# Two-layer transformer with differential, gated and banded attention and squared-ReLU MLP

A Trainium2 kernel in raw Bass, and a series of changes to it. Each change is traced through the code, then its result is given.

The kernel runs two transformer layers with activations and weights split into high and low parts, so that the PE forms each product from three matmuls in `product`. The work is cut into `Section` objects (T0, ATT, OUT, FF), and several of them repeat in a `Fori` loop on each engine. PSUM banks 0 and 1 take the T0 products, the score blocks start at bank 2, and banks 6 and 7 serve the attention transposes and PV products in turn, as well as the norm's statistics and broadcast. ACT and DVE empty the banks, Pool computes low parts and powers, and SP and Pool start the DMAs. The order between engines rests on counting semaphores whose targets inside a section mostly come from `sec.at`, that is `base` plus an offset plus the pass index times `per`.

## The inputs

The reference program's inputs, by name, type and shape:

~~~text
x_prompt: float32 [1, 1024, 1024]
x_sample: float32 [1, 64, 1024]
cache_a_k: float32 [1, 1, 256, 4, 128]
cache_a_v: float32 [1, 1, 256, 4, 128]
cache_b_k: float32 [1, 1, 256, 8, 64]
cache_b_v: float32 [1, 1, 256, 8, 64]
cache_b_logf: float32 [1, 1, 256, 8]
cache_c_k: float32 [1, 1, 256, 16, 64]
cache_c_v: float32 [1, 1, 256, 16, 64]
w_in_even: float32 [1, 1024, 3080]
b_forget: float32 [1, 8]
lam_q1: float32 [1, 64]
lam_k1: float32 [1, 64]
lam_q2: float32 [1, 64]
lam_k2: float32 [1, 64]
subln_g: float32 [1, 128]
w_out_even: float32 [1, 1024, 1024]
w_in_odd: float32 [1, 1024, 3072]
rel_bias: float32 [1, 16, 513]
w_out_odd: float32 [1, 1024, 1024]
g_pre_mix: float32 [2, 1024]
g_post_mix: float32 [2, 1024]
g_pre_ffn: float32 [2, 1024]
g_post_ffn: float32 [2, 1024]
w_ffn_up: float32 [2, 1024, 4096]
w_ffn_down: float32 [2, 4096, 1024]
~~~

## The kernel

This version passes the check below. Parts that the changes do not touch are left out, as marked.

~~~python
import concourse.bass as bass
from concourse import mybir
from contextlib import ExitStack, contextmanager
P = 128
D_MODEL, D_FF = 1024, 4096
KT_D = D_MODEL // P
N_PROMPT, N_SAMPLE, N_CACHE = 1024, 64, 256
TOK = N_PROMPT + N_SAMPLE
CHUNKS = [(0, 384), (384, 384), (768, 320)]
GROUPS = 8
FF_GROUPS = 8
KCOLS = N_PROMPT + N_CACHE + N_SAMPLE
QCOLS = TOK + 64
C_BAND = 640
SAMPLE = 8
ORDER = [7, 6, 5, 4, 3, 2, 1, SAMPLE, 0]
S_AT = [24, 18, 12, 8, 4, 0, 0, 0, 0]
NEG = -1e30
EPS = 1e-6
LAM_INIT = 0.2
N_MM = 3 * KT_D
def block_of(kind, b):
    if b == SAMPLE:
        n = N_CACHE + N_SAMPLE
        return N_PROMPT, N_PROMPT, n, {"A": 1024 - 3 * P, "B": N_PROMPT, "C": C_BAND - 3 * P}[kind]
    n = P * (b + 1) if kind != "C" else min(C_BAND, P * (b + 1))
    k0 = P * (b + 1) - n
    return P * b, k0, n, {"A": 1024 - n, "B": k0, "C": C_BAND - n}[kind]
def key_tiles(kind, b):
    _, k0, n, _ = block_of(kind, b)
    first = SAMPLE if b == SAMPLE else k0 // P
    return [(o, min(P, n - o), first + o // P) for o in range(0, n, P)]
class Use:
    def __init__(self, what, block, m, tiles, engine):
        self.what, self.block, self.m, self.tiles, self.engine = what, block, m, tiles, engine
def bank_uses(kind):
    slots = [[] for _ in range(11)]
    for n, t in enumerate(([0, 1, 2], [3, 4, 5, 6], [7, SAMPLE + 2])):
        slots[0].append(Use("V", None, 0, t, "AD"[n % 2]))
    for s in range(1, 11):
        ot = [Use("OT", ORDER[s - 2], 0, [], "A")] if s >= 2 else []
        if s == 10:
            slots[s] += ot
        else:
            b = ORDER[s - 1]
            tiles = key_tiles(kind, b)
            n = 0
            for m in range(1 if kind == "A" else 2):
                for o in range(0, len(tiles), 4):
                    slots[s].append(Use("T", b, m, tiles[o:o + 4], "AD"[n % 2]))
                    n += 1
            slots[s] += ot + [Use("PV", b, 0, tiles, "D")]
    flat = [u for slot in slots for u in slot]
    count = {"A": 0, "D": 0}
    for n, u in enumerate(flat):
        u.n = n
        count[u.engine] += 1
        u.nth = count[u.engine]
        u.bank = n % 2
        u.prev = flat[n - 2] if n >= 2 else None
    return slots, flat, count
USES = {k: bank_uses(k) for k in "ABC"}
class Section:
    def __init__(self, kind, layer, reps, per, units=0, att="", g0=0, proj=False, f=0, last=False, nxt=0):
        self.kind, self.layer, self.reps, self.per = kind, layer, reps, per
        self.units = units
        self.att, self.g0, self.proj = att, g0, proj
        self.f, self.last, self.nxt = f, last, nxt
        self.base, self.unit, self.loaded = {}, 0, 0
    def at(self, i, name, k=0):
        v = self.base.get(name, 0) + k
        return v if self.reps == 1 else i * self.per.get(name, 0) + v
    def end(self, name):
        return self.base.get(name, 0) + self.per.get(name, 0) * self.reps
    def pick(self, i, first, per):
        return first if self.reps == 1 else i * per + first
STAGE = [0, 1, 2, 0]
def stage_loads(units):
    return {f"ld{s}": 16 * sum(STAGE[u] == s for u in units) for s in range(3)}
def add(*counts):
    out = {}
    for c in counts:
        for name, v in c.items():
            out[name] = out.get(name, 0) + v
    return out
FROM_ONE = ("S", "ttr", "xpe", "xA", "xD")
def make_sections():
    out = []
    triple, quad = stage_loads(range(3)), stage_loads(range(4))
    def attention(layer, kind, g0, reps, proj):
        _, flat, count = USES[kind]
        per = dict(qkhi=2, qklo=2, S=18, ttr=18, nm=18, ex=18, ri=9, xpe=len(flat), xA=count["A"], xD=count["D"],
                   bias=16 if kind == "A" else 32, vc=16, kst=16, vst=16)
        if kind == "A":
            per.update(cs=9, comb=9, ms=9, rs=9, on2=9)
        if kind == "C":
            per.update(cm=1)
        if proj:
            per = add(per, dict(D=9, evA=9, whi=3, wlo=3, kc=16, ost=16), triple)
        else:
            per = add(per, dict(whi=1, wlo=1, ld0=16, os0=64, os1=48, ohi=8, olo=8))
        out.append(Section("ATT", layer, reps, per, units=3 * proj, att=kind, g0=g0, proj=proj))
    for layer in (0, 1):
        n = 4 if layer == 0 else 3
        out.append(Section("T0", layer, 1, add(dict(D=3 * n, evA=3 * n, whi=3, wlo=3, kc=16), triple), units=n))
        if layer == 0:
            attention(0, "A", 0, 4, True)
            attention(0, "B", 4, 3, True)
            attention(0, "B", 7, 1, False)
        else:
            attention(1, "C", 8, 7, True)
            attention(1, "C", 15, 1, False)
        out.append(Section("OUT", layer, 1, add(dict(D=24, evA=24, whi=8, wlo=8), quad, quad), units=8))
        for f, reps in ((0, 1), (1, FF_GROUPS - 2), (FF_GROUPS - 1, 1)):
            last = f == FF_GROUPS - 1
            nxt = 4 if not last else 3 if layer == 0 else 0
            per = add(dict(D=36, evA=12, evD=24, uhi=12, um=12, uu=12, whi=4 + nxt, wlo=4 + nxt), quad, stage_loads(range(nxt)))
            out.append(Section("FF", layer, reps, per, units=8, f=f, last=last, nxt=nxt))
    base, unit, loaded = add(dict(whi=4, wlo=4), quad, {name: 1 for name in FROM_ONE}), 0, 4
    for s in out:
        s.base, s.unit, s.loaded = dict(base), unit, loaded
        unit += s.reps * s.units
        loaded += s.reps * s.per["wlo"]
        base = add(base, {name: v * s.reps for name, v in s.per.items()})
    assert base["wlo"] == unit == loaded
    return out, base, unit
SECTIONS, TOTALS, UNITS = make_sections()
def section(kind, layer, last=False):
    return next(s for s in SECTIONS if s.kind == kind and s.layer == layer and (not last or s.last))
NORMS = {0: dict(pre=("pre_mix", 0)), 1: dict(post=("post_mix", 0), pre=("pre_ffn", 0)),
         2: dict(post=("post_ffn", 0), pre=("pre_mix", 1)), 3: dict(post=("post_mix", 1), pre=("pre_ffn", 1)),
         4: dict(post=("post_ffn", 1))}
JOBS = [(n, c, part) for n in range(5) for c in range(3) for part in ("post", "pre") if part in NORMS[n]]
GAINS = [(which, layer) for which in ("pre_mix", "post_mix", "pre_ffn", "post_ffn") for layer in (0, 1)]
def nth_of(n, c, part):
    return [j for j in JOBS if j[2] == part].index((n, c, part))
PLAN = {
# ... lines 138 to 142 left out
LAST_TICK = 4 * 2 + 6
def norm_pieces(engine, n, tick):
    return [(c, what) for c in range(3) for at, what in PLAN[engine]
            if 4 * c + at == tick and what.split("_")[0] in NORMS[n]]
NORM_ON = 9
def build_program(nc, x_in, w_in, gains_in, subg_in, bf_in, lam_in, kcache, vcache, logf_cache, alibi, rel_bias,
                  ident_in, identb_in, tri_in, y_out, k_out, v_out, logf_out, vband_out):
    f32, f32r, bf16 = mybir.dt.float32, mybir.dt.float32r, mybir.dt.bfloat16
    ALU, ACT, AX = mybir.AluOpType, mybir.ActivationFunctionType, mybir.AxisListType
    ctx = ExitStack()
    with ctx:
        spot = [-(-nc.sbuf_base // 32) * 32]
        def place(name, offset, shape, dt=f32, size=4):
            for n in shape[1:]:
                size *= n
            assert offset + size <= nc.sbuf_usable_end, (name, offset, size)
            return nc.alloc_sbuf_tensor_at(name, shape, dt, offset=offset), offset + -(-size // 32) * 32
        def own(name, shape, dt=f32, size=4):
            t, spot[0] = place(name, spot[0], shape, dt, size)
            return t
        XH, XL = own("XH", [P, 8 * TOK], f32r), own("XL", [P, 8 * TOK], f32r)
        WH = [own(f"WH{s}", [P, 8 * P], f32r) for s in range(4)]
        WL = [own(f"WL{s}", [P, 8 * P], f32r) for s in range(4)]
        WS = [own(f"WS{s}", [P, 8 * P]) for s in range(3)]
        ident, ones = own("ident", [P, P]), own("ones", [P, P])
        identb, trib = own("identb", [P, P], bf16, 2), own("trib", [P, P], bf16, 2)
        G = own("G", [P, 8 * KT_D])
        subg, bF, nlam = own("subg", [P, 1]), own("bF", [8, 1]), own("nlam", [P, 1])
        halfpow = own("halfpow", [P, 3])
        ST, RS = own("ST", [P, 3]), own("RS", [P, 3])
        M, NM, L, RI = (own(n, [P, 4]) for n in ("M", "NM", "L", "RI"))
        CS, MS, RSO = (own(n, [P, 2]) for n in ("CS", "MS", "RSO"))
        hold = own("hold", [P, 1])
        r, xb = spot[0], 8 * TOK * 4
        XRES, _ = place("XRES", r, [P, 8 * TOK])
        U, _ = place("U", r, [P, 8 * TOK], f32r)
# ... lines 179 to 183 left out
        TS, _ = place("TS", z2, [P, 2, 384])
# ... lines 185 to 210 left out
        x_scr = [nc.dram_tensor(f"x_scr{n}", (P, 8 * TOK), f32).ap() for n in range(3)]
        o_scr = nc.dram_tensor("o_scr", (GROUPS, P, TOK), f32).ap()
        nc_scr = nc.dram_tensor("nc_scr", (8, KCOLS), f32).ap()
        rel_t = nc.dram_tensor("rel_scr", (16, 768), f32)
        toep_scr = nc.dram_tensor("toep_scr", (16, P, C_BAND), f32).ap()
        ps = ctx.enter_context(nc.psum_tensor("ps", [P, 8, 512], f32))
        def semaphore(name):
            return ctx.enter_context(nc.semaphore("s_" + name))
# ... lines 219 to 226 left out
        sem = {n: semaphore(n) for n in names}
        sem.update({n: semaphore(n) for n in (
            "xl0 xl1 xl2 xst0 xst1 xst2 "
            "sq red ps sta st pw dg rb xs xuD xuP hs hh hlD hlP az").split()})
        sem.update({n: semaphore(n) for n in "const pad ones fabs fexp flog fl flogf fscan fst lamdot lamexp lam rbias rel rels toep vb".split()})
        block = ctx.enter_context(nc.Block())
        def wait(eng, name, value):
            if not isinstance(value, int) or value > 0:
                eng.wait_ge(sem[name], value)
        @contextmanager
        def runs(eng, sec):
            if sec.reps == 1:
                yield None
            else:
                with eng.Fori(0, sec.reps, 1) as i:
                    yield i
        def ct(buf, c, k, n=1):
            o, w = CHUNKS[c]
            return buf[:, 8 * o + k * w:8 * o + (k + n) * w]
        def gain(which, k):
            j = KT_D * GAINS.index(which) + k
            return G[:, j:j + 1]
        def norms_over(eng, first_attention):
            n = 0 if first_attention.layer == 0 else 2
            for name in ("hh", "hlD", "hlP"):
                wait(eng, name, nth_of(n, 2, "pre") + 1)
            for c in range(3):
                wait(eng, f"xst{c}", 16 * n)
            wait(eng, "fst", 48)
# ... lines 256 to 268 left out
        def _(sp):
            def load_unit(sec, i, k, u, prev):
                n = sec.pick(i, sec.loaded + k, sec.per["wlo"])
                wait(sp, "wlo", sec.pick(i, sec.loaded + k - prev + 1, sec.per["wlo"]))
                sp.dma_start(WS[STAGE[u]][:, :], w_in[n, :, :]).then_inc(sem[f"ld{STAGE[u]}"], 16)
            def load_quad(sec, i, k, units=4):
                for u in range(units):
                    load_unit(sec, i, k + u, u, (1, 4, 4, 3)[u])
# ... lines 277 to 288 left out
            for sec in SECTIONS:
# ... lines 290 to 304 left out
                elif sec.kind == "ATT":
# ... lines 306 to 308 left out
                    with runs(sp, sec) as i:
# ... lines 310 to 326 left out
                        if sec.proj:
# ... lines 328 to 334 left out
                            sp.wait_ge(sem["xA"], sec.at(i, "xA", sec.per["xA"]))
                            sp.dma_start(o_scr[sec.pick(i, sec.g0 % GROUPS, 1), :, :], OT[:, :]).then_inc(sem["ost"], 16)
                        else:
                            load_unit(sec, i, 0, 3, 3)
                            for o in range(7):
# ... lines 340 to 342 left out
                                elif o == 1:
                                    sp.wait_ge(sem["vst"], sec.at(i, "vst", 16))
                                    sp.wait_ge(sem["xpe"], sec.at(i, "xpe", 3))
                                else:
                                    sp.wait_ge(sem["olo"], sec.at(i, "olo", o - 1))
# ... lines 348 to 363 left out
        def _(pool):
            def lo_unit(sec, i, k, u):
                pool.wait_ge(sem["whi"], sec.pick(i, sec.loaded + k + 1, sec.per["wlo"]))
                pool.tensor_tensor(WL[u][:, :], WS[STAGE[u]][:, :], WH[u][:, :].bitcast(f32), ALU.subtract)\
                    .then_inc(sem["wlo"], 1)
            def norm(n, c, what):
                o, w = CHUNKS[c]
                cols = slice(8 * o, 8 * (o + w))
                if what == "post_load" and n in (2, 4):
                    pool.wait_ge(sem["D"], section("FF", n // 2 - 1, True).at(None, "D", 12 + 8 * (c + 1)))
                    pool.wait_ge(sem[f"xst{c}"], 16 * (n - 1))
                    pool.dma_start(ct(XRES, c, 0, 8), x_scr[n - 2][:, cols]).then_inc(sem[f"xl{c}"], 16)
                elif what in ("post_pow", "pre_pow"):
                    j = JOBS.index((n, c, what[:-4]))
                    pool.wait_ge(sem["st"], j + 1)
                    full = w // P
                    ins = pool.tensor_tensor(RS[:, 0:full], ST[:, 0:full], halfpow[:, 0:full], ALU.pow)
                    if w % P:
                        h = w % P
                        ins = pool.tensor_tensor(RS[0:h, full:full + 1], ST[0:h, full:full + 1], halfpow[0:h, 0:1], ALU.pow)
                    ins.then_inc(sem["pw"], 1)
                elif what == "post_x":
                    j = nth_of(n, c, "post")
                    pool.wait_ge(sem["xs"], j + 1)
                    pool.wait_ge(sem[f"xl{c}"], 16 * (n + 1))
                    pool.tensor_tensor(ct(XRES, c, 5, 3), ct(XRES, c, 5, 3), ct(ACC, c, 5, 3), ALU.add).then_inc(sem["xuP"], 1)
                    pool.wait_ge(sem["xuP"], j + 1)
                    pool.wait_ge(sem["xuD"], j + 1)
                    dst = y_out if n == 4 else x_scr[n - 1]
                    pool.dma_start(dst[:, cols], ct(XRES, c, 0, 8)).then_inc(sem[f"xst{c}"], 16)
                elif what == "pre_lo":
                    j = nth_of(n, c, "pre")
                    pool.wait_ge(sem["hh"], j + 1)
                    pool.tensor_tensor(ct(XL, c, 4, 4), ct(ACC, c, 4, 4), ct(XH, c, 4, 4).bitcast(f32), ALU.subtract)\
                        .then_inc(sem["hlP"], 1)
                    if n in (1, 3):
                        pool.wait_ge(sem["hlP"], j + 1)
                        pool.wait_ge(sem["hlD"], j + 1)
                        pool.memset(ct(ACC, c, 0, 8), 0.0).then_inc(sem["az"], 1)
            def norm_at(n, tick):
                for c, what in norm_pieces("pool", n, tick):
                    norm(n, c, what)
            first = Section("START", 0, 1, dict(wlo=4))
            for c, (o, w) in enumerate(CHUNKS):
                pool.dma_start(ct(XRES, c, 0, 8), x_in[:, 8 * o:8 * (o + w)]).then_inc(sem[f"xl{c}"], 16)
            pool.memset(ones[:, :], 1.0).then_inc(sem["ones"], 1)
            pool.memset(halfpow[:, :], -0.5).then_inc(sem["ones"], 1)
            pool.wait_ge(sem["ones"], 2)
            lo_unit(first, None, 0, 0)
            for c in range(3):
                norm(0, c, "pre_pow")
                norm(0, c, "pre_lo")
                if c == 0:
                    for u in (1, 2, 3):
                        lo_unit(first, None, u, u)
            for sec in SECTIONS:
# ... lines 420 to 431 left out
                        def rstd(k):
                            q = k % 2
                            pool.wait_ge(sem["ms"], sec.at(i, "ms", k + 1))
                            pool.tensor_tensor(RSO[:, q:q + 1], MS[:, q:q + 1], halfpow[:, 0:1], ALU.pow)\
                                .then_inc(sem["rs"], 1)
# ... lines 437 to 479 left out
        def _(act):
            def hi_unit(sec, i, k, u, uses, release):
                st = STAGE[u]
                act.wait_ge(sem[f"ld{st}"], sec.at(i, f"ld{st}", 16 * uses))
                wait(act, "D", release)
                act.copy(WH[u][:, :], WS[st][:, :]).then_inc(sem["whi"], 1)
            def norm(n, c, what):
                w = CHUNKS[c][1]
                if what in ("post_sq", "pre_sq"):
                    part = what[:-3]
                    j = JOBS.index((n, c, part))
                    if part == "pre":
                        if n == 0:
                            act.wait_ge(sem[f"xl{c}"], 16)
                        else:
                            act.wait_ge(sem["xuD"], nth_of(n, c, "post") + 1)
                            act.wait_ge(sem["xuP"], nth_of(n, c, "post") + 1)
                    elif n in (1, 3):
                        act.wait_ge(sem["evA"], section("OUT", n // 2).at(None, "evA", 12 + 4 * (c + 1)))
                    else:
                        act.wait_ge(sem["evD"], section("FF", n // 2 - 1, True).at(None, "evD", 8 * (c + 1)))
                    for h in range(2):
                        wait(act, "red", 2 * j + h)
                        act.activation(SQ[:, 0:4 * w], ct(ACC if part == "post" else XRES, c, 4 * h, 4), ACT.Square)\
                            .then_inc(sem["sq"], 1)
                elif what == "pre_hi":
                    act.wait_ge(sem["hs"], nth_of(n, c, "pre") + 1)
                    act.copy(ct(XH, c, 0, 8), ct(ACC, c, 0, 8)).then_inc(sem["hh"], 1)
            def norm_at(n, tick):
                for c, what in norm_pieces("act", n, tick):
                    norm(n, c, what)
            def empty_qkv(s, bank):
                c, u = s // 3, s % 3
                t0, w = CHUNKS[c]
                if u == 0:
                    act.activation(QT[:, t0:t0 + w], bank[:, 0:w], ACT.Copy, scale=0.125).then_inc(sem["evA"], 1)
                elif u == 1 and c < 2:
                    act.copy(KT[:, t0:t0 + w], bank[:, 0:w]).then_inc(sem["evA"], 1)
                elif u == 1:
                    act.copy(KT[:, t0:N_PROMPT], bank[:, 0:N_PROMPT - t0])
                    act.copy(KT[:, N_PROMPT + N_CACHE:], bank[:, N_PROMPT - t0:w]).then_inc(sem["evA"], 1)
                else:
                    act.copy(VT[:, t0:t0 + w], bank[:, 0:w]).then_inc(sem["evA"], 1)
            first = Section("START", 0, 1, {})
            act.nop().then_inc(sem["xA"], 1)
            for u in range(3):
                hi_unit(first, None, u, u, 1, 0)
            for c in range(3):
                norm(0, c, "pre_sq")
                norm(0, c, "pre_hi")
                if c == 0:
                    hi_unit(first, None, 3, 3, 2, 0)
            act.wait_ge(sem["rbias"], 16)
            act.copy(RB1[:, 383:767], RB0[:, 129:513][:, ::-1]).then_inc(sem["rel"], 1)
            act.copy(RB1[:, 767:768], RB0[:, 128:129]).then_inc(sem["rel"], 1)
            act.copy(RB1[:, 0:383], RB0[:, 512:513].to_broadcast([16, 383])).then_inc(sem["rel"], 1)
            act.wait_ge(sem["const"], 96)
            act.wait_ge(sem["rels"], 16)
            for sec in SECTIONS:
                if sec.kind == "T0":
# ... lines 540 to 546 left out
                    if sec.layer == 0:
                        for c, (t0, w) in enumerate(CHUNKS):
                            act.wait_ge(sem["D"], 10 + c)
                            act.activation(ZF[:, t0:t0 + w], ps[0:8, (9 + c) % 2, 0:w], ACT.Identity, bias=bF[:, 0:1])\
                                .then_inc(sem["evA"], 1)
                        act.wait_ge(sem["lamdot"], 2)
                        act.activation(LP[:, :], LP[:, :], ACT.Exp).then_inc(sem["lamexp"], 1)
# ... lines 554 to 557 left out
                elif sec.kind == "ATT":
# ... lines 559 to 562 left out
                    with runs(act, sec) as i:
                        def empty(use):
                            act.wait_ge(sem["xpe"], sec.at(i, "xpe", use.n + 1))
                            bank = ps[:, 6 + use.bank, :]
                            if use.what == "OT":
                                q0 = block_of(kind, use.block)[0]
                                w = N_SAMPLE if use.block == SAMPLE else P
                                if kind == "A":
                                    act.activation(OT[:, q0:q0 + w], bank[:, 0:w], ACT.Copy, scale=subg[:, 0:1]).then_inc(sem["xA"], 1)
                                else:
                                    act.copy(OT[:, q0:q0 + w], bank[:, 0:w]).then_inc(sem["xA"], 1)
                                return
                            for dst, src in transposed(use, bank):
                                ins = act.copy(dst, src)
                            ins.then_inc(sem["xA"], 1)
                        def exps(s, m):
                            n, q = block_of(kind, ORDER[s])[2], 2 * (s % 2) + m
                            act.wait_ge(sem["nm"], sec.at(i, "nm", 2 * s + m + 1))
                            act.activation(PR[:, s % 2, m, 0:n], PR[:, s % 2, m, 0:n], ACT.Exp, bias=NM[:, q:q + 1],
                                           accum_out=L[:, q:q + 1]).then_inc(sem["ex"], 1)
                        def empty_dense(s):
                            u = s % 3
                            act.wait_ge(sem["D"], sec.at(i, "D", s + 1))
                            if u == 0:
                                act.wait_ge(sem["qklo"], sec.at(i, "qklo", 1))
                            elif u == 1:
                                act.wait_ge(sem["qklo"], sec.at(i, "qklo", 2))
                                act.wait_ge(sem["kst"], sec.at(i, "kst", 16))
                            else:
                                act.wait_ge(sem["vst"], sec.at(i, "vst", 16))
                                act.wait_ge(sem["xpe"], sec.at(i, "xpe", 3))
                            empty_qkv(s, ps[:, s % 2, :])
                        def output_hi(o):
                            if o < 7:
                                act.wait_ge(sem[f"os{o % 2}"], sec.at(i, f"os{o % 2}", 16 * (o // 2 + 1)))
                            else:
                                act.wait_ge(sem["xA"], sec.at(i, "xA", sec.per["xA"]))
                            act.wait_ge(sem["D"], sec.at(i, "D"))
                            src = (QT, VT)[o % 2] if o < 7 else OT
                            for c, (t0, w) in enumerate(CHUNKS):
                                ins = act.copy(ct(XH, c, o), src[:, t0:t0 + w])
                            ins.then_inc(sem["ohi"], 1)
# ... lines 605 to 647 left out
                else:
                    with runs(act, sec) as i:
                        for t in range(12):
# ... lines 651 to 653 left out
                            if t >= 2 or sec.base.get("um", 0):
                                act.wait_ge(sem["um"], sec.at(i, "um", t - 1))
                            act.activation(TU[:, t % 2, 0:w], ps[:, t % 6, 0:w], ACT.Relu).then_inc(sem["evA"], 1)
                            act.wait_ge(sem["evA"], sec.at(i, "evA", t + 1))
                            if sec.f == 0:
                                act.wait_ge(sem[f"xst{c}"], 16 * (1 + 2 * sec.layer))
# ... lines 660 to 675 left out
        def _(dve):
            def norm(n, c, what):
                part, step = what.split("_")
                w = CHUNKS[c][1]
                j = JOBS.index((n, c, "pre" if step == "lo" else part))
                if step == "red":
                    wait(dve, "sta", j)
                    for h, buf in enumerate((PSa, PSb)):
                        dve.wait_ge(sem["sq"], 2 * j + h + 1)
                        dve.tensor_reduce(buf[:, 0:w], SQ[:, 0:4 * w].rearrange("p (k w) -> p w k", k=4), AX.X, ALU.add)\
                            .then_inc(sem["red"], 1)
                    dve.wait_ge(sem["red"], 2 * j + 2)
                    dve.tensor_tensor(PSa[:, 0:w], PSa[:, 0:w], PSb[:, 0:w], ALU.add).then_inc(sem["ps"], 1)
                elif step == "diag":
                    full, h = w // P, w % P
                    dve.wait_ge(sem["sta"], j + 1)
                    wait(dve, "pw", j)
                    ins = dve.tensor_scalar(ST[:, 0:full], ps[:, 6, 0:full], 1.0 / D_MODEL, EPS, ALU.mult, ALU.add)
                    if h:
                        ins = dve.tensor_scalar(ST[0:h, full:full + 1], ps[0:h, 6, full:full + 1], 1.0 / D_MODEL, EPS, ALU.mult, ALU.add)
                    ins.then_inc(sem["st"], 1)
                    dve.wait_ge(sem["pw"], j + 1)
                    wait(dve, "rb", j)
                    for q in range(full + (h > 0)):
                        v = P if q < full else h
                        ins = dve.tensor_scalar(DG[0:v, q * P:q * P + v], ident[0:v, 0:v], RS[0:v, q:q + 1], None, ALU.mult)
                    ins.then_inc(sem["dg"], 1)
                elif step in ("x", "h"):
                    src = ACC if step == "x" else XRES
                    dve.wait_ge(sem["rb"], j + 1)
                    if step == "h" and n:
                        dve.wait_ge(sem["xuP"], nth_of(n, c, "post") + 1)
                        dve.wait_ge(sem["xuD"], nth_of(n, c, "post") + 1)
                    for k in range(KT_D):
                        ins = dve.scalar_tensor_tensor(out=ct(ACC, c, k), in0=ct(src, c, k), scalar=gain(NORMS[n][part], k),
                                                       in1=ps[:, 7, 0:w], op0=ALU.mult, op1=ALU.mult)
                    if step == "h":
                        ins.then_inc(sem["hs"], 1)
                    else:
                        ins.then_inc(sem["xs"], 1)
                        dve.wait_ge(sem["xs"], nth_of(n, c, "post") + 1)
                        dve.wait_ge(sem[f"xl{c}"], 16 * (n + 1))
                        dve.tensor_tensor(ct(XRES, c, 0, 5), ct(XRES, c, 0, 5), ct(ACC, c, 0, 5), ALU.add).then_inc(sem["xuD"], 1)
                elif step == "lo":
                    dve.wait_ge(sem["hh"], nth_of(n, c, "pre") + 1)
                    dve.tensor_tensor(ct(XL, c, 0, 4), ct(ACC, c, 0, 4), ct(XH, c, 0, 4).bitcast(f32), ALU.subtract)\
                        .then_inc(sem["hlD"], 1)
            def norm_at(n, tick):
                for c, what in norm_pieces("dve", n, tick):
                    norm(n, c, what)
            for name in ("ttr", "xD"):
                dve.nop().then_inc(sem[name], 1)
            dve.wait_ge(sem["const"], 96)
            dve.tensor_scalar(subg[:, :], subg[:, :], 1.0 - LAM_INIT, None, ALU.mult).then_inc(sem["lam"], 1)
            for c in range(3):
                for what in ("pre_red", "pre_diag", "pre_h", "pre_lo"):
                    norm(0, c, what)
            for sec in SECTIONS:
                if sec.kind == "T0" and sec.layer == 0:
                    dve.wait_ge(sem["fl"], 80)
                    for k in range(2):
                        dve.tensor_tensor_reduce(out=LQ[:, 2 * k, :], in0=LQ[:, 2 * k, :], in1=LQ[:, 2 * k + 1, :],
                                                 scale=1.0, scalar=0.0, op0=ALU.mult, op1=ALU.add,
                                                 accum_out=LP[:, k:k + 1]).then_inc(sem["lamdot"], 1)
                    dve.wait_ge(sem["evA"], 12)
                    dve.scalar_tensor_tensor(out=FA[:, 0:TOK], in0=ZF[:, 0:TOK], scalar=-1.0, in1=ZF[:, 0:TOK],
                                             op0=ALU.mult, op1=ALU.max).then_inc(sem["fabs"], 1)
# ... lines 743 to 745 left out
                    dve.wait_ge(sem["lam"], 2)
                    dve.tensor_scalar(nlam[:, :], nlam[:, :], -LAM_INIT, None, ALU.add).then_inc(sem["lam"], 1)
                    dve.wait_ge(sem["flog"], 1)
                    for t0, t1, to in ((0, N_PROMPT, 0), (N_PROMPT, TOK, N_PROMPT + N_CACHE)):
# ... lines 750 to 759 left out
                elif sec.kind == "ATT":
# ... lines 761 to 765 left out
                    with runs(dve, sec) as i:
                        def scores(s, m):
                            _, _, n, b0 = block_of(kind, ORDER[s])
                            q = 2 * (s % 2) + m
                            dve.wait_ge(sem["S"], sec.at(i, "S", 2 * s + m + 1))
                            dve.memset(hold[:, :], 0.0)
                            dve.tensor_tensor_reduce(
                                out=PR[:, s % 2, m, 0:n], in0=ps[:, 2 + 2 * m:4 + 2 * m, :].rearrange("p b n -> p (b n)")[:, 0:n],
                                in1=BIAS[:, 0 if kind == "A" else m, b0:b0 + n], scale=1.0, scalar=-3.0e38,
                                op0=ALU.add, op1=ALU.max, accum_out=M[:, q:q + 1]).then_inc(sem["ttr"], 1)
                            dve.wait_ge(sem["ttr"], sec.at(i, "ttr", 2 * s + m + 1))
                            dve.tensor_scalar(NM[:, q:q + 1], M[:, q:q + 1], -1.0, None, ALU.mult).then_inc(sem["nm"], 1)
                        def set_free(s):
                            if s < 2:
                                wait(dve, "xpe", sec.at(i, "xpe"))
                            else:
                                last = [use for use in USES[kind][1] if use.what == "T" and use.block == ORDER[s - 2]][-1]
                                dve.wait_ge(sem["xpe"], sec.at(i, "xpe", last.n + 1))
                        def empty(use, s):
                            dve.wait_ge(sem["xpe"], sec.at(i, "xpe", use.n + 1))
                            bank = ps[:, 6 + use.bank, :]
                            if use.what != "PV":
                                for dst, src in transposed(use, bank):
                                    ins = dve.tensor_copy(dst, src)
                                ins.then_inc(sem["xD"], 1)
                                return
                            k, q = s - 1, 2 * ((s - 1) % 2)
                            dve.wait_ge(sem["ri"], sec.at(i, "ri", k + 1))
                            if kind != "A":
                                dve.tensor_scalar(ON[:, 0:64], bank[:, 0:64], RI[:, q:q + 1], None, ALU.mult)
                                dve.tensor_scalar(ON[:, 64:P], bank[:, 64:P], RI[:, q + 1:q + 2], None, ALU.mult).then_inc(sem["xD"], 1)
                                return
                            dve.tensor_scalar(ON[:, :], bank[:, 0:P], RI[:, q:q + 1], None, ALU.mult).then_inc(sem["xD"], 1)
# ... lines 799 to 812 left out
                        def normed(k):
                            dve.wait_ge(sem["rs"], sec.at(i, "rs", k + 1))
                            dve.tensor_scalar(ON[:, :], ON[:, :], RSO[:, k % 2:k % 2 + 1], None, ALU.mult).then_inc(sem["on2"], 1)
# ... lines 816 to 850 left out
                elif sec.kind == "FF":
                    with runs(dve, sec) as i:
                        for t in range(12):
                            c, u = t // 4, t % 4
                            w = CHUNKS[c][1]
                            dve.wait_ge(sem["evA"], sec.at(i, "evA", t + 1))
                            dve.tensor_tensor(TS[:, t % 2, 0:w], TU[:, t % 2, 0:w], TU[:, t % 2, 0:w], ALU.mult).then_inc(sem["um"], 1)
                            dve.wait_ge(sem["um"], sec.at(i, "um", t + 1))
# ... lines 859 to 863 left out
                        for t in range(12):
                            c, u = t // 4, t % 4
                            w = CHUNKS[c][1]
                            for v in (2 * t, 2 * t + 1):
# ... lines 868 to 872 left out
                                acc = ct(ACC, c, 2 * u + v % 2)
                                dve.tensor_tensor(acc, ps[:, v % 6, 0:w], acc, ALU.add).then_inc(sem["evD"], 1)
                            if sec.last:
                                norm_at(2 + 2 * sec.layer, t - 3)
# ... lines 877 to 880 left out
        def _(pe):
            def norm(n, c, what):
                part, step = what.split("_")
                w, j = CHUNKS[c][1], JOBS.index((n, c, part))
                if step == "stat":
                    pe.wait_ge(sem["ps"], j + 1)
                    wait(pe, "st", j)
                    for q in range(-(-w // P)):
                        v = min(P, w - q * P)
                        ins = pe.matmul(ps[0:v, 6, q:q + 1], PSa[:, q * P:q * P + v], ones[:, 0:1], start=True, stop=True)
                    ins.then_inc(sem["sta"], 1)
                else:
                    pe.wait_ge(sem["dg"], j + 1)
                    if j:
                        pn, pc, pp = JOBS[j - 1]
                        pe.wait_ge(sem["xs" if pp == "post" else "hs"], nth_of(pn, pc, pp) + 1)
                    for q in range(-(-w // P)):
                        v = min(P, w - q * P)
                        ins = pe.matmul(ps[:, 7, q * P:q * P + v], ones[0:v, :], DG[0:v, q * P:q * P + v], start=True, stop=True)
                    ins.then_inc(sem["rb"], 1)
            def norm_at(n, tick):
                for c, what in norm_pieces("pe", n, tick):
                    norm(n, c, what)
            def product(bank, w, c, slot, k, m, src, tiles, lo):
                t, p = m // 3, m % 3
                wt = (WH, WH, WL)[p][slot][:, (k + t) * P:(k + t + 1) * P]
                xt = ct((src, lo[0], src)[p], c, t + (0, lo[1], 0)[p])
                return pe.matmul(bank[:, 0:w], wt, xt, start=m == 0, stop=m == 3 * tiles - 1, skip_group_check=False)
            def step(bank, c, slot):
                for m in range(N_MM):
                    ins = product(bank, CHUNKS[c][1], c, slot, 0, m, XH, KT_D, (XL, 0))
                ins.then_inc(sem["D"], 1)
            def weights(sec, i, u):
                per = {"ATT": 3, "FF": 8}.get(sec.kind, 0)
                pe.wait_ge(sem["wlo"], sec.pick(i, sec.unit + u + 1, per))
            def h_ready(n, c):
                pe.wait_ge(sem["hlD"], nth_of(n, c, "pre") + 1)
                pe.wait_ge(sem["hlP"], nth_of(n, c, "pre") + 1)
            for name in ("S", "xpe"):
                pe.nop().then_inc(sem[name], 1)
            pe.wait_ge(sem["ones"], 2)
            for c in range(3):
                norm(0, c, "pre_stat")
                norm(0, c, "pre_bc")
            for sec in SECTIONS:
                if sec.kind == "T0":
                    for s in range(3 * sec.units):
                        c, u = (s // 3, s % 3) if s < 9 else (s - 9, 3)
                        if s >= 2:
                            pe.wait_ge(sem["evA"], sec.at(None, "evA", s - 1))
                        else:
                            wait(pe, "evD", sec.at(None, "evD", s - 5))
                        if c == 0:
                            weights(sec, None, u)
                        if u == 0:
                            h_ready(2 * sec.layer, c)
                        step(ps[:, s % 2, :], c, u)
                        if sec.layer == 1:
                            norm_at(2, NORM_ON + s)
                elif sec.kind == "ATT":
                    kind = sec.att
                    if sec.g0 % GROUPS == 0:
                        pe.wait_ge(sem["pad"], 2 * (sec.layer + 1))
                        pe.wait_ge(sem["hs"], nth_of(2 * sec.layer, 2, "pre") + 1)
                    with runs(pe, sec) as i:
                        def scores(s, m):
                            q0, k0, n, _ = block_of(kind, ORDER[s])
                            wait(pe, "ttr", sec.at(i, "ttr", 2 * (s - 1) + m + 1 if s else 0))
                            if s == 0:
                                pe.wait_ge(sem["qklo"], sec.at(i, "qklo", 2))
                            rows = slice(64 * m, 64 * m + 64)
# ... lines 952 to 962 left out
                        def use_bank(use, s):
                            if use.prev is None:
                                wait(pe, "xA", sec.at(i, "xA"))
                                wait(pe, "xD", sec.at(i, "xD"))
                            else:
                                name = "x" + use.prev.engine
                                pe.wait_ge(sem[name], sec.at(i, name, use.prev.nth))
                            bank = ps[:, 6 + use.bank, :]
                            if use.what == "V":
                                pe.wait_ge(sem["evA"], sec.at(i, "evA"))
                                for k, t in enumerate(use.tiles):
                                    t0, v = (t * P, P) if t < 8 else (N_PROMPT, N_SAMPLE)
# ... lines 975 to 983 left out
                            elif use.what == "OT":
# ... lines 985 to 987 left out
                                else:
                                    pv = [v for v in USES[kind][1] if v.what == "PV" and v.block == use.block][0]
                                    pe.wait_ge(sem["xD"], sec.at(i, "xD", pv.nth))
                                ins = pe.transpose(bank[:, 0:P], ON[:, :], ident[:, :])
                            else:
# ... lines 993 to 998 left out
                                for m in range(1 if kind == "A" else 2):
                                    f = slice(0, P) if kind == "A" else slice(64 * m, 64 * m + 64)
                                    for n, (o, v, t) in enumerate(use.tiles):
                                        ins = pe.matmul(bank[:, f], PT[0:v, m, o // P, :], V[0:v, t, f],
                                                        start=n == 0, stop=n == len(use.tiles) - 1)
                            ins.then_inc(sem["xpe"], 1)
                        for s in range(11):
                            uses = USES[kind][0][s]
# ... lines 1007 to 1075 left out
def kernel(**inputs):
# ... lines 1077 to 1081 left out
    def feature_major(x):
        t = x.T.reshape(KT_D, P, TOK).transpose(1, 0, 2)
        return np.concatenate([t[:, :, o:o + w].reshape(P, -1) for o, w in CHUNKS], axis=1)
    def unit(w):
        return w.reshape(KT_D, P, P).transpose(1, 0, 2).reshape(1, P, KT_D * P)
    def columns(w, c0):
        return unit(w[:, c0:c0 + P])
    def mlp_units(up, down):
        out = []
        for f in range(FF_GROUPS):
            out += [columns(up, (4 * f + u) * P) for u in range(4)]
            d = down[4 * P * f:4 * P * (f + 1)].reshape(4, P, 4, 2, P)
            out += [d[:, :, u].transpose(1, 2, 0, 3).reshape(1, P, -1) for u in range(4)]
        return out
# ... lines 1096 to 1108 left out
    def k_tiles(cache, n):
        return cache.reshape(N_CACHE, n, P).transpose(1, 2, 0)
    def v_tiles(cache, n):
        return cache.reshape(2, P, n, P).transpose(2, 1, 0, 3)
# ... lines 1113 to 1127 left out
    for name, v in arrays.items():
        arrays[name] = v = np.ascontiguousarray(v)
        args[name] = nc.dram_tensor(name, v.shape, mybir.dt.from_np(v.dtype), kind="ExternalInput").ap()
    for name, shape in outputs.items():
        args[name] = nc.dram_tensor(name, shape, mybir.dt.float32, kind="ExternalOutput").ap()
# ... lines 1133 to 1137 left out
    def rows(t, heads):
        n = t.shape[2]
        return t.transpose(2, 0, 1).reshape(1, 1, n, heads, -1)
# ... lines 1141 to 1151 left out
~~~

## The check

Each version is built for the chip and then run in the instruction-level simulator with its race detector on. The run must end, and the outputs must be finite and agree with the reference within bounds. A version can fail by a data race (a PSUM bank conflict among them), a semaphore race, a deadlock, NaN or inf, wrong values, a read of memory that it has not written, or a refusal by the build. The simulator fills memory that was never written with NaN and refuses most reads of bytes that still belong to an earlier tile.

## Change 1, to the kernel above

~~~diff
--- before.py
+++ after.py
@@ -891,12 +891,9 @@
                     ins.then_inc(sem["sta"], 1)
                 else:
                     pe.wait_ge(sem["dg"], j + 1)
-                    if j:
-                        pn, pc, pp = JOBS[j - 1]
-                        pe.wait_ge(sem["xs" if pp == "post" else "hs"], nth_of(pn, pc, pp) + 1)
                     for q in range(-(-w // P)):
                         v = min(P, w - q * P)
-                        ins = pe.matmul(ps[:, 7, q * P:q * P + v], ones[0:v, :], DG[0:v, q * P:q * P + v], start=True, stop=True)
+                        ins = pe.matmul(ps[:, 6 + j % 2, q * P:q * P + v], ones[0:v, :], DG[0:v, q * P:q * P + v], start=True, stop=True)
                     ins.then_inc(sem["rb"], 1)
             def norm_at(n, tick):
                 for c, what in norm_pieces("pe", n, tick):
@@ -906,10 +903,14 @@
                 wt = (WH, WH, WL)[p][slot][:, (k + t) * P:(k + t + 1) * P]
                 xt = ct((src, lo[0], src)[p], c, t + (0, lo[1], 0)[p])
                 return pe.matmul(bank[:, 0:w], wt, xt, start=m == 0, stop=m == 3 * tiles - 1, skip_group_check=False)
-            def step(bank, c, slot):
+            def step(bank, c, slot, n=None, tick=None):
                 for m in range(N_MM):
+                    if n is not None and m == N_MM // 2:
+                        norm_at(n, tick - 0.5)
                     ins = product(bank, CHUNKS[c][1], c, slot, 0, m, XH, KT_D, (XL, 0))
                 ins.then_inc(sem["D"], 1)
+                if n is not None:
+                    norm_at(n, tick)
             def weights(sec, i, u):
                 per = {"ATT": 3, "FF": 8}.get(sec.kind, 0)
                 pe.wait_ge(sem["wlo"], sec.pick(i, sec.unit + u + 1, per))
@@ -919,9 +920,9 @@
             for name in ("S", "xpe"):
                 pe.nop().then_inc(sem[name], 1)
             pe.wait_ge(sem["ones"], 2)
-            for c in range(3):
-                norm(0, c, "pre_stat")
-                norm(0, c, "pre_bc")
+            norm(0, 0, "pre_stat")
+            norm(0, 0, "pre_bc")
+            norm(0, 1, "pre_stat")
             for sec in SECTIONS:
                 if sec.kind == "T0":
                     for s in range(3 * sec.units):
@@ -934,9 +935,12 @@
                             weights(sec, None, u)
                         if u == 0:
                             h_ready(2 * sec.layer, c)
-                        step(ps[:, s % 2, :], c, u)
                         if sec.layer == 1:
-                            norm_at(2, NORM_ON + s)
+                            step(ps[:, s % 2, :], c, u, 2, NORM_ON + s)
+                        else:
+                            step(ps[:, s % 2, :], c, u)
+                        if sec.layer == 0 and s < 3:
+                            norm(0, *((1, "pre_bc"), (2, "pre_stat"), (2, "pre_bc"))[s])
                 elif sec.kind == "ATT":
                     kind = sec.att
                     if sec.g0 % GROUPS == 0:
~~~

The change sends the PE's norm broadcast to bank `6 + j % 2` instead of bank 7, drops its wait on `xs` or `hs`, and moves norm pieces into `step` and between the first products. Two things are to be checked: whether `ps[:, 7, 0:w]`, as the DVE's `norm` reads it, holds job `j`'s broadcast, and whether every write to banks 6 and 7 follows the last read of what it replaces.

`JOBS[0]` is `(0, 0, "pre")`, so its broadcast has j = 0 and goes to `ps[:, 6 + j % 2, ...]`, bank 6; then `rb` is 1. The DVE's `pre_h` of that job waits for `rb` 1 and reads `in1=ps[:, 7, 0:w]` with w = 384. Up to there the PE has written only bank 6. Bank 7 is first written by job 1, behind `dg` 2, which the DVE raises after this read; `step` uses banks 0 and 1, behind `hlD` 1. Job 0 therefore multiplies by 384 columns that nothing has written.

Job 0's write to bank 6 waits for `dg` 1, after the DVE's statistics read raised `st`. Job 1's write waits for `dg` 2, behind job 0's `pre_h` in a strict FIFO queue (the Trainium skill, "PSUM — Partial Sum Buffer"). These opening writes are ordered.

A second fault is a circle: at s = 2 the PE waits for `evA` 1, ACT first needs `hs` 3, the DVE `rb` 3, and that broadcast follows step 2. Job 0's read precedes even step 0.

Verdict: it reads memory that it has not written, or goes out of bounds.

Result: the version read memory that it had not written, or went out of bounds.

~~~text
RuntimeError: Attempt to read data for psum tensor ps (id: 1) accessed memory that's uninitialized
~~~

## Change 2, to the kernel above

~~~diff
--- before.py
+++ after.py
@@ -60,13 +60,12 @@
         u.prev = flat[n - 2] if n >= 2 else None
     return slots, flat, count
 USES = {k: bank_uses(k) for k in "ABC"}
+def find(kind, what, block):
+    return [u for u in USES[kind][1] if u.what == what and u.block == block]
 class Section:
-    def __init__(self, kind, layer, reps, per, units=0, att="", g0=0, proj=False, f=0, last=False, nxt=0):
+    def __init__(self, kind, layer, reps, per, **more):
         self.kind, self.layer, self.reps, self.per = kind, layer, reps, per
-        self.units = units
-        self.att, self.g0, self.proj = att, g0, proj
-        self.f, self.last, self.nxt = f, last, nxt
-        self.base, self.unit, self.loaded = {}, 0, 0
+        self.__dict__.update(more)
     def at(self, i, name, k=0):
         v = self.base.get(name, 0) + k
         return v if self.reps == 1 else i * self.per.get(name, 0) + v
@@ -83,7 +82,6 @@
         for name, v in c.items():
             out[name] = out.get(name, 0) + v
     return out
-FROM_ONE = ("S", "ttr", "xpe", "xA", "xD")
 def make_sections():
     out = []
     triple, quad = stage_loads(range(3)), stage_loads(range(4))
@@ -99,7 +97,7 @@
             per = add(per, dict(D=9, evA=9, whi=3, wlo=3, kc=16, ost=16), triple)
         else:
             per = add(per, dict(whi=1, wlo=1, ld0=16, os0=64, os1=48, ohi=8, olo=8))
-        out.append(Section("ATT", layer, reps, per, units=3 * proj, att=kind, g0=g0, proj=proj))
+        out.append(Section("ATT", layer, reps, per, att=kind, g0=g0, proj=proj))
     for layer in (0, 1):
         n = 4 if layer == 0 else 3
         out.append(Section("T0", layer, 1, add(dict(D=3 * n, evA=3 * n, whi=3, wlo=3, kc=16), triple), units=n))
@@ -110,16 +108,16 @@
         else:
             attention(1, "C", 8, 7, True)
             attention(1, "C", 15, 1, False)
-        out.append(Section("OUT", layer, 1, add(dict(D=24, evA=24, whi=8, wlo=8), quad, quad), units=8))
+        out.append(Section("OUT", layer, 1, add(dict(D=24, evA=24, whi=8, wlo=8), quad, quad)))
         for f, reps in ((0, 1), (1, FF_GROUPS - 2), (FF_GROUPS - 1, 1)):
             last = f == FF_GROUPS - 1
             nxt = 4 if not last else 3 if layer == 0 else 0
             per = add(dict(D=36, evA=12, evD=24, uhi=12, um=12, uu=12, whi=4 + nxt, wlo=4 + nxt), quad, stage_loads(range(nxt)))
-            out.append(Section("FF", layer, reps, per, units=8, f=f, last=last, nxt=nxt))
-    base, unit, loaded = add(dict(whi=4, wlo=4), quad, {name: 1 for name in FROM_ONE}), 0, 4
+            out.append(Section("FF", layer, reps, per, f=f, last=last, nxt=nxt))
+    base, unit, loaded = add(dict(whi=4, wlo=4), quad), 0, 4
     for s in out:
         s.base, s.unit, s.loaded = dict(base), unit, loaded
-        unit += s.reps * s.units
+        unit += s.reps * {"T0": getattr(s, "units", 0), "ATT": 3 * getattr(s, "proj", 0), "OUT": 8, "FF": 8}[s.kind]
         loaded += s.reps * s.per["wlo"]
         base = add(base, {name: v * s.reps for name, v in s.per.items()})
     assert base["wlo"] == unit == loaded
@@ -404,6 +402,7 @@
                 for c, what in norm_pieces("pool", n, tick):
                     norm(n, c, what)
             first = Section("START", 0, 1, dict(wlo=4))
+            first.loaded = 0
             for c, (o, w) in enumerate(CHUNKS):
                 pool.dma_start(ct(XRES, c, 0, 8), x_in[:, 8 * o:8 * (o + w)]).then_inc(sem[f"xl{c}"], 16)
             pool.memset(ones[:, :], 1.0).then_inc(sem["ones"], 1)
@@ -521,7 +520,7 @@
                 else:
                     act.copy(VT[:, t0:t0 + w], bank[:, 0:w]).then_inc(sem["evA"], 1)
             first = Section("START", 0, 1, {})
-            act.nop().then_inc(sem["xA"], 1)
+            first.base = {}
             for u in range(3):
                 hi_unit(first, None, u, u, 1, 0)
             for c in range(3):
@@ -916,8 +915,6 @@
             def h_ready(n, c):
                 pe.wait_ge(sem["hlD"], nth_of(n, c, "pre") + 1)
                 pe.wait_ge(sem["hlP"], nth_of(n, c, "pre") + 1)
-            for name in ("S", "xpe"):
-                pe.nop().then_inc(sem[name], 1)
             pe.wait_ge(sem["ones"], 2)
             for c in range(3):
                 norm(0, c, "pre_stat")
~~~

The change drops `FROM_ONE` from the starting counts, removes the opening `nop` increments of `xA`, `S` and `xpe`, and lets `Section` set only the attributes it is given. Two things are to be checked: whether every `Section` attribute is set wherever it is read, and whether the waits on `ttr` and `xD` count from the value those semaphores hold when the first attention section starts.

The loop in `make_sections` sets `base`, `unit` and `loaded` on every section. T0 is given `units`, ATT `att`, `g0` and `proj`, FF `f`, `last` and `nxt`; `section` reads `s.last` only after the kind test, for "FF". The START objects get `loaded = 0` and `base = {}`, which `lo_unit` and `hi_unit` read. Every printed read finds its attribute.

`base` now starts `ttr` and `xD` at 0, but the DVE keeps `for name in ("ttr", "xD"):` with its `nop` increments, so both hold 1. In `scores(0, 0)` of pass 0 the wait after the reduce asks `ttr` for 1, which the `nop` has supplied. The `tensor_scalar` into `NM` then reads `M` unordered against the reduce's `accum_out`. The Trainium skill ("VectorE: DVE Perf Modes") states that the DVE's drain does not make such a same-engine read safe.

`xD` has the same surplus: `flat[3]` waits for `xD` 1 before reusing bank 7. That T use needs block 7's exponentials, which `exps` forms after `nm`, so `M` is met first.

Verdict: it fails with a data race.

Result: the version failed with a data race.

~~~text
RaceCondition: Single-core race (core 0)
READ(M_73) without proper synchronization with prior op WRITE(M_73) which is DVE instruction #67, but this READ is only synchronized with DVE instructions through #64.
Prior Instruction I-3676 : DVE TENSOR_TENSOR_REDUCE_ADD_MAX out=[dt.float32@PR_99_set:[[4096, 128], [1, 1024]], dt.float32@M_73_set:[[4, 128], [1, 1]]] in=[dt.float32@ps_set+1024:[[4096, 128], [1, 1024]], dt.float32@BIAS_98_set:[[2688, 128], [1, 1024]], -300000000000000000000000000000000000000, 1] isa_opcode=174 verify=True op_name=TENSOR_TENSOR_REDUCE_ADD_MAX rd1_en=True subdim=0 shape=CustomDveShape.TTSS imm2=0.0 row=2 perf_max=0 stateful=False 
[cut]
~~~

## Change 3, to the kernel above

~~~diff
--- before.py
+++ after.py
@@ -60,13 +60,12 @@
         u.prev = flat[n - 2] if n >= 2 else None
     return slots, flat, count
 USES = {k: bank_uses(k) for k in "ABC"}
+def find(kind, what, block):
+    return [u for u in USES[kind][1] if u.what == what and u.block == block]
 class Section:
-    def __init__(self, kind, layer, reps, per, units=0, att="", g0=0, proj=False, f=0, last=False, nxt=0):
+    def __init__(self, kind, layer, reps, per, **more):
         self.kind, self.layer, self.reps, self.per = kind, layer, reps, per
-        self.units = units
-        self.att, self.g0, self.proj = att, g0, proj
-        self.f, self.last, self.nxt = f, last, nxt
-        self.base, self.unit, self.loaded = {}, 0, 0
+        self.__dict__.update(more)
     def at(self, i, name, k=0):
         v = self.base.get(name, 0) + k
         return v if self.reps == 1 else i * self.per.get(name, 0) + v
@@ -83,7 +82,6 @@
         for name, v in c.items():
             out[name] = out.get(name, 0) + v
     return out
-FROM_ONE = ("S", "ttr", "xpe", "xA", "xD")
 def make_sections():
     out = []
     triple, quad = stage_loads(range(3)), stage_loads(range(4))
@@ -99,7 +97,7 @@
             per = add(per, dict(D=9, evA=9, whi=3, wlo=3, kc=16, ost=16), triple)
         else:
             per = add(per, dict(whi=1, wlo=1, ld0=16, os0=64, os1=48, ohi=8, olo=8))
-        out.append(Section("ATT", layer, reps, per, units=3 * proj, att=kind, g0=g0, proj=proj))
+        out.append(Section("ATT", layer, reps, per, att=kind, g0=g0, proj=proj))
     for layer in (0, 1):
         n = 4 if layer == 0 else 3
         out.append(Section("T0", layer, 1, add(dict(D=3 * n, evA=3 * n, whi=3, wlo=3, kc=16), triple), units=n))
@@ -110,16 +108,16 @@
         else:
             attention(1, "C", 8, 7, True)
             attention(1, "C", 15, 1, False)
-        out.append(Section("OUT", layer, 1, add(dict(D=24, evA=24, whi=8, wlo=8), quad, quad), units=8))
+        out.append(Section("OUT", layer, 1, add(dict(D=24, evA=24, whi=8, wlo=8), quad, quad)))
         for f, reps in ((0, 1), (1, FF_GROUPS - 2), (FF_GROUPS - 1, 1)):
             last = f == FF_GROUPS - 1
             nxt = 4 if not last else 3 if layer == 0 else 0
             per = add(dict(D=36, evA=12, evD=24, uhi=12, um=12, uu=12, whi=4 + nxt, wlo=4 + nxt), quad, stage_loads(range(nxt)))
-            out.append(Section("FF", layer, reps, per, units=8, f=f, last=last, nxt=nxt))
-    base, unit, loaded = add(dict(whi=4, wlo=4), quad, {name: 1 for name in FROM_ONE}), 0, 4
+            out.append(Section("FF", layer, reps, per, f=f, last=last, nxt=nxt))
+    base, unit, loaded = add(dict(whi=4, wlo=4), quad), 0, 4
     for s in out:
         s.base, s.unit, s.loaded = dict(base), unit, loaded
-        unit += s.reps * s.units
+        unit += s.reps * {"T0": getattr(s, "units", 0), "ATT": 3 * getattr(s, "proj", 0), "OUT": 8, "FF": 8}[s.kind]
         loaded += s.reps * s.per["wlo"]
         base = add(base, {name: v * s.reps for name, v in s.per.items()})
     assert base["wlo"] == unit == loaded
@@ -404,6 +402,7 @@
                 for c, what in norm_pieces("pool", n, tick):
                     norm(n, c, what)
             first = Section("START", 0, 1, dict(wlo=4))
+            first.loaded = 0
             for c, (o, w) in enumerate(CHUNKS):
                 pool.dma_start(ct(XRES, c, 0, 8), x_in[:, 8 * o:8 * (o + w)]).then_inc(sem[f"xl{c}"], 16)
             pool.memset(ones[:, :], 1.0).then_inc(sem["ones"], 1)
@@ -521,7 +520,7 @@
                 else:
                     act.copy(VT[:, t0:t0 + w], bank[:, 0:w]).then_inc(sem["evA"], 1)
             first = Section("START", 0, 1, {})
-            act.nop().then_inc(sem["xA"], 1)
+            first.base = {}
             for u in range(3):
                 hi_unit(first, None, u, u, 1, 0)
             for c in range(3):
@@ -723,8 +722,6 @@
             def norm_at(n, tick):
                 for c, what in norm_pieces("dve", n, tick):
                     norm(n, c, what)
-            for name in ("ttr", "xD"):
-                dve.nop().then_inc(sem[name], 1)
             dve.wait_ge(sem["const"], 96)
             dve.tensor_scalar(subg[:, :], subg[:, :], 1.0 - LAM_INIT, None, ALU.mult).then_inc(sem["lam"], 1)
             for c in range(3):
@@ -916,8 +913,6 @@
             def h_ready(n, c):
                 pe.wait_ge(sem["hlD"], nth_of(n, c, "pre") + 1)
                 pe.wait_ge(sem["hlP"], nth_of(n, c, "pre") + 1)
-            for name in ("S", "xpe"):
-                pe.nop().then_inc(sem[name], 1)
             pe.wait_ge(sem["ones"], 2)
             for c in range(3):
                 norm(0, c, "pre_stat")
~~~

The change drops `FROM_ONE` and the opening `nop` increments of all five semaphores it names, and lets `Section` set only the attributes it is given. Two things are to be checked: whether each wait on `S`, `ttr`, `xpe`, `xA` and `xD` still names the same instruction's increment, the loop's first pass included, and whether `units`, `proj`, `last`, `base` and `loaded` are set wherever they are read.

All five semaphores stand at 0 when the first ATT section starts, and `base.get(name, 0)` gives 0. The first block's wait on `S` asks for 1, and its wait on `ttr` asks for 1, raised by its own reduce. Kind A has 34 uses, 20 emptied by ACT and 14 by DVE. `use_bank` raises `xpe` once per use and `empty` raises `xA` or `xD` once, as `per` counts; use n waits for n + 1. Targets of zero occur only on pass 0, among them those of the first two uses, `set_free` for s < 2 and the PE's `scores(0, m)`. They guard an earlier pass, and none exists; bank 7's last norm read is covered by the PE's wait for `hs` 3. On pass 1 these targets are 20, 14, 34 and 18.

`base`, `unit` and `loaded` are set for every section in the loop, and the START objects get `loaded = 0` and `base = {}`. `units` is read for T0, `proj` for ATT or through `getattr`, and `last` for FF after the kind test. The dictionary gives the same unit counts, and the `assert` holds at 193.

Verdict: it passes the check.

Result: the version passed the check.

## Change 4, on top of change 3

~~~diff
--- before.py
+++ after.py
@@ -82,6 +82,7 @@
         for name, v in c.items():
             out[name] = out.get(name, 0) + v
     return out
+FROM_ONE = ("S", "ttr", "xpe", "xA", "xD")
 def make_sections():
     out = []
     triple, quad = stage_loads(range(3)), stage_loads(range(4))
@@ -114,7 +115,7 @@
             nxt = 4 if not last else 3 if layer == 0 else 0
             per = add(dict(D=36, evA=12, evD=24, uhi=12, um=12, uu=12, whi=4 + nxt, wlo=4 + nxt), quad, stage_loads(range(nxt)))
             out.append(Section("FF", layer, reps, per, f=f, last=last, nxt=nxt))
-    base, unit, loaded = add(dict(whi=4, wlo=4), quad), 0, 4
+    base, unit, loaded = add(dict(whi=4, wlo=4), quad, {name: 1 for name in FROM_ONE}), 0, 4
     for s in out:
         s.base, s.unit, s.loaded = dict(base), unit, loaded
         unit += s.reps * {"T0": getattr(s, "units", 0), "ATT": 3 * getattr(s, "proj", 0), "OUT": 8, "FF": 8}[s.kind]
@@ -521,6 +522,7 @@
                     act.copy(VT[:, t0:t0 + w], bank[:, 0:w]).then_inc(sem["evA"], 1)
             first = Section("START", 0, 1, {})
             first.base = {}
+            act.nop().then_inc(sem["xA"], 1)
             for u in range(3):
                 hi_unit(first, None, u, u, 1, 0)
             for c in range(3):
@@ -722,6 +724,8 @@
             def norm_at(n, tick):
                 for c, what in norm_pieces("dve", n, tick):
                     norm(n, c, what)
+            for name in ("ttr", "xD"):
+                dve.nop().then_inc(sem[name], 1)
             dve.wait_ge(sem["const"], 96)
             dve.tensor_scalar(subg[:, :], subg[:, :], 1.0 - LAM_INIT, None, ALU.mult).then_inc(sem["lam"], 1)
             for c in range(3):
@@ -913,6 +917,8 @@
             def h_ready(n, c):
                 pe.wait_ge(sem["hlD"], nth_of(n, c, "pre") + 1)
                 pe.wait_ge(sem["hlP"], nth_of(n, c, "pre") + 1)
+            for name in ("S", "xpe"):
+                pe.nop().then_inc(sem[name], 1)
             pe.wait_ge(sem["ones"], 2)
             for c in range(3):
                 norm(0, c, "pre_stat")
~~~

The change starts the counts of the five `FROM_ONE` semaphores at one again and gives each an opening `nop` increment on ACT, DVE or PE. Two things are to be checked: whether each of `S`, `ttr`, `xpe`, `xA` and `xD` receives exactly one increment beyond those its sections count, and whether every wait on them takes its value through `Section.base`.

`base` starts at 1 for the five names, and no `per` contains the extra one. ACT raises `xA` by one `nop`, the DVE raises `ttr` and `xD` once each, and the PE `S` and `xpe` once each. All five stand outside `runs`, ahead of the first wait of their engine, so each fires once. Besides them, a pass of kind A raises `xpe` 34 times, `xA` 20, `xD` 14 and `ttr` 18. Each semaphore thus carries exactly one surplus increment, and a target of 1 + k needs k real ones.

The waits on `S` and `ttr` in `scores`, on `xpe` in `set_free` and `empty`, and on `xA` and `xD` in `use_bank` all go through `sec.at`, as do SP's and ACT's. The first block asks `ttr` for 2, the `nop` plus its own reduce; use 0 asks `xpe` for 2. SP's `sec.at(i, "xA", sec.per["xA"])` is 21 on pass 0. A target of exactly 1 occurs only where no earlier use exists, and the `nop` meets it. After four passes `base["ttr"]` is 73, again one above the 72 reduces.

Verdict: it passes the check.

Result: the version passed the check.
